# A change to a kernel

A Trainium2 kernel in Tile. Each change is traced through the code before it is run; then its result is given, and at the end why.

## The reference

~~~python
import numpy as np
def setup_inputs():
    B, S, D, K = 8, 4096, 512, 8
    return {
        "x": np.random.randn(B, S, D).astype(np.float32),
        "kernel": np.random.randn(K, D, D).astype(np.float32),
    }
def reference(x, kernel):
    B, S, D = x.shape
    K = kernel.shape[0]
    out = np.zeros_like(x)
    for k in range(K):
        if k == 0:
            shifted = x
        else:
            shifted = np.concatenate([np.zeros((B, k, D), dtype=np.float32), x[:, :-k, :]], axis=1)
        out += np.matmul(shifted, kernel[k])
    return out.astype(np.float32)
import numpy as _np_drawn
_drawn = setup_inputs
def setup_inputs():
    _np_drawn.random.seed(254267279)
    return _drawn()
~~~

## The kernel

This version passes the check below. Lines that stand in the diff are not repeated here, as marked.

~~~python
from contextlib import ExitStack
import concourse.bass as bass
import concourse.tile as tile
from concourse import bass_utils, mybir
# ... lines 5 to 10 stand in the diff
    tc: tile.TileContext,
    x: bass.AP,
    kernel: bass.AP,
    out: bass.AP,
):
    nc = tc.nc
    B, S, D = x.shape
    K = kernel.shape[0]
    P = 128
# ... lines 20 to 27 stand in the diff
    SUB = mybir.AluOpType.subtract
    MUL = mybir.AluOpType.mult
    PSUM = bass.MemoryType.PSUM
    xr = x.rearrange("b (g t) d -> (b g) t d", t=RUN)
    orr = out.rearrange("b (g t) d -> (b g) t d", t=RUN)
# ... lines 33 to 125 stand in the diff
            nc.tensor.matmul(pw[:, h], lhsT=zero[:, 0:P], rhs=zero, start=True, stop=True)
    def transpose_pe(name, k, src, t0, t1):
        o = pair(k).bitcast(bf).rearrange("p a (b d) -> p (a b) d", b=2)
        for t in range(t0, t1):
            for c in range(DC):
# ... lines 131 to 524 stand in the diff
    import numpy as _np
    import concourse.bacc as _bacc
    import concourse.tile as _tile
    from concourse import mybir as _mybir
    from concourse.bass_utils import run_bass_kernel_spmd as _run
    nc = _bacc.Bacc("TRN2", target_bir_lowering=False, num_devices=1)
    arrays, args = {}, []
    for name in _INS:
        a = _np.ascontiguousarray(inputs[name])
        if a.dtype.kind in "iu":
            a = a.astype(_np.int64)
        arrays[f"in_{name}_dram"] = a
        args.append(nc.dram_tensor(f"in_{name}_dram", a.shape, _mybir.dt.from_np(a.dtype), kind="ExternalInput").ap())
    for i, (shape, dtype) in enumerate(_OUTS):
        dt = _mybir.dt.from_np(_np.dtype(dtype))
        args.append(nc.dram_tensor(f"out_{i}_dram", shape, dt, kind="ExternalOutput").ap())
    with _tile.TileContext(nc) as tc:
        kernel_body(tc, *args)
    r = _run(nc, [arrays], core_ids=[0])
    got = tuple(r.results[0][f"out_{i}_dram"] for i in range(len(_OUTS)))
    return got[0]
~~~

## The check

Each version is built for the chip and then run in the instruction-level simulator with its race detector on. The run must end, and the outputs must be finite and agree with the reference within bounds. A version can fail by a data race, a semaphore race, a deadlock, NaN or inf, wrong values, a read of memory that it has not written, or a refusal by the build. The simulator fills memory that was never written with NaN and refuses most reads of bytes that still belong to an earlier tile. Tile gives a tile its slot at its first write; tiles of one tag take their slots in the order in which the code first writes them, while other ready work may be reordered; a deadlock over slots is found when the kernel is built.

## Change 1, to the kernel above

~~~diff
--- before.py
+++ after.py
@@ -5,6 +5,8 @@
 from concourse._compat import with_exitstack
 from concourse.masks import make_identity
 LO, HI, MID = 0, 1, 2
+H1, H0, MI, PL = 0, 1, 2, 3
+LEAF = (1, 2, 3, 4, 5, 6)
 @with_exitstack
 def kernel_body(
     ctx: ExitStack,
@@ -20,8 +22,9 @@
     DC = D // P
     RUN = B * S // P
     G = S // RUN
-    NIT = RUN // K
-    assert K == 8 and D == 512 and S % RUN == 0 and RUN % K == 0
+    HEAD, STEP, R = 2 * K, 12, 20
+    NB = (RUN - HEAD) // STEP
+    assert K == 8 and D == 512 and S % RUN == 0 and RUN == HEAD + NB * STEP
     bf = mybir.dt.bfloat16
     f32 = mybir.dt.float32
     ADD = mybir.AluOpType.add
@@ -33,93 +36,206 @@
     kr = kernel.rearrange("k (c p) d -> p c k d", p=P)
     wpool = ctx.enter_context(tc.tile_pool(name="w", bufs=1))
     spool = ctx.enter_context(tc.tile_pool(name="s", bufs=1))
-    xpool = ctx.enter_context(tc.tile_pool(name="x", bufs=2))
+    ypool = ctx.enter_context(tc.tile_pool(name="y", bufs=5))
+    dpool = ctx.enter_context(tc.tile_pool(name="xd", bufs=NB * STEP // 4, space=bass.MemoryType.DRAM))
+    ppool = ctx.enter_context(tc.tile_pool(name="p", bufs=1, space=PSUM))
     ctx.enter_context(tc.manual_schedule())
     W = {}
-    for a in (LO, HI, MID):
+    for a in (H1, H0, MI):
         for b_ in (LO, HI, MID):
             for c_ in (LO, HI, MID):
-                W[a, b_, c_] = wpool.tile([P, DC, D], bf, name=f"w{a}{b_}{c_}")
-    XT = spool.tile([P, K, D], bf, name="XT")
-    D4 = spool.tile([P, K, D], bf, name="D4")
-    D42 = spool.tile([P, K, D], bf, name="D42")
-    D421 = spool.tile([P, K, D], bf, name="D421")
-    D41 = spool.tile([P, 4, D], bf, name="D41")
-    D2 = spool.tile([P, 5, D], bf, name="D2")
-    D21 = spool.tile([P, 4, D], bf, name="D21")
-    D1 = spool.tile([P, 2, D], bf, name="D1")
-    F21 = spool.tile([P, 4, D], bf, name="F21")
-    F0 = spool.tile([P, D], bf, name="F0")
-    A1 = spool.tile([P, 2, D], bf, name="A1")
+                if a != H0 or b_ == MID or c_ != MID:
+                    W[a, b_, c_] = wpool.tile([P, DC, D], bf, name=f"w{a}{b_}{c_}")
+    WP = wpool.tile([P, 9 * DC, D], bf, name="w3")
+    for i, bc in enumerate(((MID, HI), (MID, LO), (MID, MID), (LO, MID), (HI, MID),
+                            (LO, HI), (HI, HI), (LO, LO), (HI, LO))):
+        W[(PL, *bc)] = WP[:, DC * i:DC * i + DC]
+    XR = spool.tile([P, R, D], bf, name="XR")
+    Z = spool.tile([P, 11, D], bf, name="Z")
+    SX = [spool.tile([P, 5, D], bf, name=f"S{i}") for i in range(2)]
+    F = spool.tile([P, 4, D], bf, name="F")
+    AX = [spool.tile([P, 2, D], bf, name=f"A{i}") for i in range(2)]
+    DT = spool.tile([P, D], f32, name="DT")
+    ident = spool.tile([P, P], bf, name="ident")
+    junk = spool.tile([P, 2], bf, name="junk")
+    def wide(z):
+        return z.bitcast(f32).rearrange("p (t b) d -> p t (b d)", b=2)
+    D4, D42, zero = WP[:, 0:8], Z[:, 0:8], Z[:, 10]
+    E4, T4, T42 = W[MI, MID, HI], W[MI, MID, LO], W[MI, MID, MID]
+    held = {(2, 1): F, (0, 0): WP[:, 12:16], (0, 1): WP[:, 16:20]}
     def tt(o, a, b, op):
         nc.vector.tensor_tensor(out=o, in0=a, in1=b, op=op)
-    def load(out, src):
-        nc.gpsimd.dma_start(out=out, in_=src)
-    xin = {}
-    def load_x(i, h):
-        xin[i, h] = xpool.tile([P, 4, D], bf, name="xin")
-        load(xin[i, h], xr[:, K * i + 4 * h:K * i + 4 * h + 4, :])
-    def transpose_x(i, h):
-        nc.sync.dma_start_transpose(
-            out=XT[:, 4 * h:4 * h + 4, :].rearrange("p j (c m) -> p (j c) m", m=P),
-            in_=xin[i, h].rearrange("p j d -> p (j d)"))
-    def pairs(z):
-        return z.rearrange("p (a b) d -> p a (b d)", b=2)
-    def prep_m():
-        tt(D1[:, 0:2], XT[:, 7::-7], XT[:, 0:2], ADD)
-        tt(pairs(D2[:, 1:5]), pairs(XT)[:, 3::-3], pairs(XT)[:, 0:2], ADD)
-    def prep_d27():
-        tt(D2[:, 0], XT[:, 5], XT[:, 7], ADD)
-    def prep_d21():
-        tt(D21[:, 0:4], D2[:, 0:4], D2[:, 1:5], ADD)
-    def prep_d4(h):
-        a, b = (XT[:, 4:8], XT[:, 0:4]) if h == LO else (XT[:, 0:4], XT[:, 4:8])
-        tt(D4[:, 4 * h:4 * h + 4], a, b, ADD)
-    def prep_d41(h):
-        if h == LO:
-            tt(D41[:, 0:2], D4[:, 7::-7], D4[:, 0:2], ADD)
-        else:
-            tt(D41[:, 2:4], D4[:, 3:5], D4[:, 4:6], ADD)
-    def prep_d42(h):
-        if h == LO:
-            tt(pairs(D42)[:, 0:2], pairs(D4)[:, 3::-3], pairs(D4)[:, 0:2], ADD)
-        else:
-            tt(D42[:, 4:8], D4[:, 2:6], D4[:, 4:8], ADD)
-    def prep_d421(h):
-        if h == LO:
-            tt(D421[:, 0:4:2], D42[:, 7:0:-6], D42[:, 0:4:2], ADD)
-            tt(D421[:, 1:4:2], D42[:, 0:4:2], D42[:, 1:4:2], ADD)
-        else:
-            tt(D421[:, 4:8], D42[:, 3:7], D42[:, 4:8], ADD)
-    ppool = ctx.enter_context(tc.tile_pool(name="p", bufs=1, space=PSUM))
     def pair(k):
         return ppool.tile([P, 2, D], f32, name=f"pp{k}")
-    H, HF = XT, D421.bitcast(f32).rearrange("p (t b) d -> p t (b d)", b=2)
-    nc.sync.dma_start(out=HF, in_=xr[:, RUN - 4:RUN, :])
-    load_x(0, 0)
-    zero = spool.tile([P, D], bf, name="zero")
-    nc.vector.memset(zero, 0.0)
-    U1 = zero
+    def load(o, src):
+        nc.gpsimd.dma_start(out=o, in_=src)
+    def rows(o, t, n):
+        load(o, xr[:, t:t + n, :])
+    def transpose(t, src):
+        o = place(t)
+        nc.sync.dma_start_transpose(
+            out=XR[:, o:o + 4, :].rearrange("p j (c m) -> p (j c) m", m=P),
+            in_=src.rearrange("p j d -> p (j d)"))
+    xd = {}
+    def load_x(t):
+        if t < RUN:
+            xd[t] = dpool.tile([P, 4, D], bf, name="xd")
+            rows(xd[t], t, 4)
+    def behind(z):
+        nc.gpsimd.tensor_copy(out=junk, in_=z[:, 0:2])
+    def transpose_x(t):
+        if t < RUN:
+            transpose(t, xd[t])
+    def place(t):
+        return (t + 4) % R
+    def product(bank, comp, w, start):
+        for c in range(DC):
+            nc.tensor.matmul(bank, lhsT=comp[:, c * P:(c + 1) * P], rhs=w[:, c, :],
+                             start=start and c == 0, stop=c == DC - 1,
+                             skip_group_check=True)
+    class Node:
+        def __init__(self, k, t, a, comps=None):
+            self.k, self.t, self.a, self.comps = k, t, a, comps
+            self.z, self.o = (XR, place(t - 3)) if k < 6 else (Z, 4 if a in (MI, H0) else 0)
+            self.leaf = k in LEAF or k >= 6 and a == H0
+            self.p = {}
+    def zsum(o, t0, t1, n, op):
+        done = 0
+        while done < n:
+            p0, p1 = place(t0 + done), place(t1 + done)
+            m = min(n - done, R - p0, R - p1)
+            tt(Z[:, o + done:o + done + m], XR[:, p0:p0 + m], XR[:, p1:p1 + m], op)
+            done += m
+    def node_z(n):
+        t = n.t
+        if n.a == PL:
+            zsum(0, t - 3, t + 1, 7, ADD)
+        elif n.a == MI:
+            zsum(4, t + 1, t - 3, 7, SUB)
+        elif n.a == H1:
+            zsum(0, t - 7, t + 1, 7, SUB)
+        else:
+            zsum(7, t, t + 8, 4, SUB)
+    def node_A(n):
+        tt(AX[n.k % 2], n.z[:, n.o + 2:n.o + 4], n.z[:, n.o + 3:n.o + 5], ADD)
+    def node_s(n):
+        tt(SX[n.k % 2], n.z[:, n.o:n.o + 5], n.z[:, n.o + 2:n.o + 7], ADD)
+    def node_F(n, b_):
+        if not n.leaf:
+            s = SX[n.k % 2]
+            tt(F[:, 2 * b_:2 * b_ + 2], s[:, 2 * b_:2 * b_ + 2], s[:, 2 * b_ + 1:2 * b_ + 3], ADD)
+    def comps(n):
+        s, a = SX[n.k % 2], AX[n.k % 2]
+        u, s = n.comps or (n.z[:, n.o + 3], [s[:, j] for j in range(5)])
+        return u, [a[:, 0], a[:, 1]], s, [F[:, j] for j in range(4)]
+    def node_a1(n):
+        n.q = pair(3)
+        u, a, _, _ = comps(n)
+        if n.leaf:
+            product(n.q[:, 1], u, W[n.a, MID, MID], True)
+            nc.scalar.mul(out=n.q[:, 0], in_=n.q[:, 1], mul=-1.0)
+        else:
+            product(n.q[:, 1], a[1], W[n.a, MID, HI], True)
+            nc.scalar.copy(out=n.q[:, 0], in_=n.q[:, 1])
+    def node_a0(n):
+        product(n.q[:, 0], comps(n)[1][0], W[n.a, MID, LO], False)
+    def node_u(n):
+        u, a, _, _ = comps(n)
+        if n.leaf:
+            product(n.q[:, 1], a[1], W[n.a, MID, HI], False)
+        else:
+            product(n.q[:, 1], u, W[n.a, MID, MID], False)
+    def node_seed(n, b_):
+        n.p[b_] = pair((2 * n.k + b_) % 3)
+        o, q = (n.p[b_], n.q) if n.leaf else (n.p[b_][:, 1], n.q[:, 1])
+        if b_ == LO:
+            nc.scalar.copy(out=o, in_=q)
+        else:
+            nc.scalar.mul(out=o, in_=q, mul=-1.0)
+    def node_dts(n):
+        if not n.leaf:
+            nc.scalar.copy(out=DT, in_=n.q[:, 0])
+    def node_v(n, b_):
+        if not n.leaf:
+            product(n.p[b_][:, 1], comps(n)[2][1 + 2 * b_], W[n.a, b_, MID], False)
+    def node_d(n, b_):
+        if n.leaf:
+            return
+        p = n.p[b_]
+        if b_ == LO:
+            tt(p[:, 0], DT, p[:, 1], SUB)
+        else:
+            nc.vector.scalar_tensor_tensor(out=p[:, 0], in0=p[:, 1], scalar=-1.0,
+                                           in1=DT, op0=MUL, op1=SUB)
+    def node_l(n, b_, j):
+        o = n.p[b_][:, j]
+        if n.leaf:
+            for c_ in (LO, HI):
+                product(o, comps(n)[2][2 * b_ + j + c_], W[n.a, b_, c_], False)
+        else:
+            product(o, comps(n)[3][2 * b_ + j], W[n.a, b_, j], False)
+    def store(t, y):
+        nc.sync.dma_start(out=orr[:, t:t + 2, :], in_=y)
+    first, cc, dd = {}, {}, {}
+    def y_tile():
+        return ypool.tile([P, 2, D], f32, name="y")
+    def node_y(n, b_, a):
+        y = first[n.t, a, b_]
+        tt(y, y, n.p[b_], ADD if a == H1 else SUB)
+    def store_first(t, a, b_):
+        store(t + 4 * a + 2 * b_, first[t, a, b_])
+    def node_e(n, b_):
+        p, t = n.p[b_], n.t + 2 * b_
+        if n.k < 4:
+            y = wide(held[n.k, b_]) if (n.k, b_) in held else y_tile()
+            nc.scalar.copy(out=y, in_=p)
+            first[n.t, n.a, b_] = y
+        elif n.k < 6:
+            node_y(n, b_, H1)
+            node_y(n, b_, H0)
+        elif n.a == PL:
+            cc[b_] = y_tile()
+            nc.scalar.mul(out=cc[b_], in_=p, mul=0.5)
+        elif n.a == MI:
+            dd[b_] = y_tile()
+            nc.vector.scalar_tensor_tensor(out=dd[b_], in0=p, scalar=-0.5,
+                                           in1=cc[b_], op0=MUL, op1=ADD)
+        elif n.a == H1:
+            y = y_tile()
+            tt(y, p, dd[b_], ADD)
+            store(t, y)
+        elif n.k == len(nodes) - 1 and b_ == HI:
+            for j, eng in enumerate((nc.scalar, nc.sync)):
+                tt(dd[b_][:, j], dd[b_][:, j], p[:, j], SUB)
+                eng.dma_start(out=orr[:, t + 8 + j, :], in_=dd[b_][:, j])
+        else:
+            tt(dd[b_], dd[b_], p, SUB)
+            store(t + 8, dd[b_])
+    def middle(n, b_):
+        nc.vector.scalar_tensor_tensor(out=cc[b_], in0=cc[b_], scalar=2.0,
+                                       in1=dd[b_], op0=MUL, op1=SUB)
+        store(n.t + 4 + 2 * b_, cc[b_])
     def load_w(tap):
         n = K - 1 - tap
         load(W[n >> 2, n >> 1 & 1, n & 1], kr[:, :, tap, :])
-    def mid(level, u, v):
-        if level == 0:
-            return W[MID, u, v], W[HI, u, v], W[LO, u, v]
-        if level == 1:
-            return W[u, MID, v], W[u, HI, v], W[u, LO, v]
-        return W[u, v, MID], W[u, v, LO], W[u, v, HI]
-    def mid_dve(*which):
-        o, u, v = mid(*which)
-        tt(o, u, v, SUB)
-    def mid_neg(u, v):
-        nc.scalar.mul(out=W[MID, u, v], in_=W[LO, u, v], mul=-1.0)
-    def mid_acc(u, v):
-        nc.gpsimd.dma_start(out=W[MID, u, v], in_=W[HI, u, v], accum_op=ADD)
-    load_w(4)
-    load(H[:, 1:4], xr[:, RUN - 7:RUN - 4, :])
-    ident = spool.tile([P, P], bf, name="ident")
-    make_identity(nc, ident)
+    def wsum(a, b_, c_):
+        o = W[a, b_, c_]
+        if a == MI and b_ != MID and c_ != MID:
+            tt(o, W[H0, b_, c_], W[H1, b_, c_], SUB)
+        elif b_ == c_ == MID:
+            tt(o, W[a, MID, LO], W[a, MID, HI], SUB)
+        elif b_ == MID:
+            tt(o, W[a, HI, c_], W[a, LO, c_], SUB)
+        else:
+            tt(o, W[a, b_, LO], W[a, b_, HI], SUB)
+    def plus(*which):
+        for b_, c_ in which:
+            tt(W[PL, b_, c_], W[H0, b_, c_], W[H1, b_, c_], ADD)
+    H, HF = XR[:, 8:16], wide(WP[:, 0:8])
+    XF = XR[:, 0:8]
+    xin = {(0, 0): WP[:, 12:16], (0, 4): WP[:, 16:20], (8, 0): W[PL, LO, LO], (8, 4): W[PL, HI, LO]}
+    def load_xin(t, h):
+        rows(xin[t, h], t + h, 4)
     bank = {}
     def fill(pw):
         for h in range(2):
@@ -131,394 +247,267 @@
                 nc.tensor.transpose(o[:, t - t0, c * P:(c + 1) * P], src[:, t, c * P:(c + 1) * P],
                                     ident)
         bank[name] = o[:, 0:t1 - t0]
-    for k in range(6):
-        fill(pair(k % 4))
-    XF = D42
-    def product(bank, comp, w, start):
-        for c in range(DC):
-            nc.tensor.matmul(bank, lhsT=comp[:, c * P:(c + 1) * P], rhs=w[:, c, :],
-                             start=start and c == 0, stop=c == DC - 1,
-                             skip_group_check=True)
-    mpool = ctx.enter_context(tc.tile_pool(name="m", bufs=2))
-    cpool = ctx.enter_context(tc.tile_pool(name="c", bufs=2))
-    fpool = ctx.enter_context(tc.tile_pool(name="f", bufs=2))
-    ypool = ctx.enter_context(tc.tile_pool(name="y", bufs=4))
-    class Node:
-        pass
-    def streams(i, a):
-        if a == MID and i == 0:
-            return (F0, [D1[:, 0], D1[:, 1]], [D2[:, 1], D2[:, 3]],
-                    [F21[:, j] for j in range(4)])
-        if (i, a) == (1, MID):
-            return (U1, [A1[:, 0], A1[:, 1]], [D21[:, 0], D21[:, 2]],
-                    [F21[:, j] for j in range(4)])
-        if a == MID:
-            return (XT[:, 0], [D1[:, 0], D1[:, 1]], [D2[:, 1], D2[:, 3]],
-                    [D21[:, j] for j in range(4)])
-        o = 4 * a
-        if (i, a) == (1, LO):
-            return (T4[:, 0], [D41[:, 0], D41[:, 1]], [T42[:, 0], T42[:, 2]],
-                    [D421[:, j] for j in range(4)])
-        if (i, a) == (1, HI):
-            return (D4[:, 4], [D41[:, 2], D41[:, 3]], [D42[:, 4], D42[:, 6]],
-                    [D421[:, j] for j in range(4)])
-        return (D4[:, o], [D41[:, 2 * a], D41[:, 2 * a + 1]], [D42[:, o], D42[:, o + 2]],
-                [D421[:, o + j] for j in range(4)])
-    def node_a1(k):
-        n = Node()
-        nodes.append(n)
-        n.k, (n.i, n.a) = k, order[k]
-        a = n.a
-        n.s = streams(n.i, a)
-        n.q = pair(3)
-        product(n.q[:, 1], n.s[1][1], W[a, MID, HI], True)
-        nc.scalar.copy(out=n.q[:, 0], in_=n.q[:, 1])
-        n.p = {}
-    def node_a0(n):
-        product(n.q[:, 0], n.s[1][0], W[n.a, MID, LO], False)
-    def node_u(n):
-        product(n.q[:, 1], n.s[0], W[n.a, MID, MID], False)
-    def node_seed(n, b_):
-        n.p[b_] = pair((2 * n.k + b_) % 3)
-        if b_ == LO:
-            nc.scalar.copy(out=n.p[b_][:, 1], in_=n.q[:, 1])
-        else:
-            nc.scalar.mul(out=n.p[b_][:, 1], in_=n.q[:, 1], mul=-1.0)
-    def node_dts(n):
-        n.dts = cpool.tile([P, D], f32, name="dts")
-        nc.scalar.copy(out=n.dts, in_=n.q[:, 0])
-    def node_v(n, b_):
-        product(n.p[b_][:, 1], n.s[2][b_], W[n.a, b_, MID], False)
-    def node_d(n, b_):
-        p = n.p[b_]
-        if b_ == LO:
-            tt(p[:, 0], n.dts, p[:, 1], SUB)
-        else:
-            nc.vector.scalar_tensor_tensor(out=p[:, 0], in0=p[:, 1], scalar=-1.0,
-                                           in1=n.dts, op0=MUL, op1=SUB)
-    ms = {}
-    def node_l(n, b_, j):
-        product(n.p[b_][:, j], n.s[3][2 * b_ + j], W[n.a, b_, j], False)
-    def store(i, a, b_, y):
-        t0 = K * i + 4 * a + 2 * b_
-        nc.sync.dma_start(out=orr[:, t0:t0 + 2, :], in_=y)
-    first = {}
-    def node_y(n, b_, a):
-        y = first[n.i, a, b_]
-        tt(y, y, n.p[b_], ADD if a == LO else SUB)
-    def node_e(n, b_):
-        p = n.p[b_]
-        if n.k < 4:
-            pool, name = ((mpool, "ms"), (ypool, "y"), (fpool, "f"), (ypool, "y"))[n.k]
-            y = pool.tile([P, 2, D], f32, name=name)
-            nc.scalar.copy(out=y, in_=p)
-            first[n.i, n.a, b_] = y
-        elif n.a == MID:
-            ms[b_] = mpool.tile([P, 2, D], f32, name="ms")
-            nc.scalar.copy(out=ms[b_], in_=p)
-        else:
-            y = ypool.tile([P, 2, D], f32, name="y")
-            if b_ == HI and n.k == len(order) - 1:
-                for j, eng in enumerate((nc.scalar, nc.sync)):
-                    tt(y[:, j], p[:, j], ms[b_][:, j], ADD if n.a == LO else SUB)
-                    eng.dma_start(out=orr[:, K * n.i + 4 * n.a + 2 * b_ + j, :], in_=y[:, j])
-            else:
-                tt(y, p, ms[b_], ADD if n.a == LO else SUB)
-                store(n.i, n.a, b_, y)
-    order = [(0, LO), (1, LO), (0, HI), (1, HI), (0, MID), (1, MID)]
-    order += [(i, a) for i in range(2, NIT) for a in (MID, LO, HI)]
-    nodes = [Node()]
-    n0 = nodes[0]
-    n0.k, (n0.i, n0.a) = 0, order[0]
-    n0.p = {0: pair(0), 1: pair(1)}
-    E4, T4, T42 = W[MID, MID, HI], W[MID, MID, LO], W[MID, MID, MID]
+    nodes = [
+        Node(0, 0, H1),
+        Node(1, 8, H1, (T4[:, 0], [D42[:, 7]] + [T42[:, j] for j in range(4)])),
+        Node(2, 0, H0, (D4[:, 4], [D42[:, j] for j in range(3, 8)])),
+        Node(3, 8, H0, (D4[:, 4], [D42[:, j] for j in range(3, 8)])),
+        Node(4, 0, MI), Node(5, 8, MI)]
+    nodes += [Node(6 + 4 * k + i, HEAD + STEP * k, a) for k in range(NB)
+              for i, a in enumerate((PL, MI, H1, H0))]
+    n0, n1, n2, n3, n4, n5, n6, n7 = nodes[:8]
     def direct(m, t):
         n = K // 2 - 1 - m
         product(n0.p[t // 2][:, t % 2], D4[:, t - m] if t >= m else E4[:, 4 + t - m],
-                W[LO, n >> 1, n & 1], m == 0)
-    C0, C1 = W[MID, HI, MID], W[MID, LO, MID]
+                W[H1, n >> 1, n & 1], m == 0)
     def to(z):
         return z.rearrange("p t (c m) -> p t c m", m=P)[:, :, :, 1:P]
     def prev(z):
         return z.rearrange("p t (c m) -> p t c m", m=P)[:, :, :, 0:P - 1]
     def first_run(z):
         nc.vector.memset(z[:, :, 0:D:G], 0.0)
+    X4, X8 = XR[:, 8:12], XR[:, 12:16]
+    def start_n0():
+        n0.p = {0: pair(0), 1: pair(1)}
+    nc.sync.dma_start(out=HF, in_=xr[:, RUN - 4:RUN, :])
     nc.scalar.copy(out=H[:, 4:6], in_=HF[:, 0:2])
+    load_w(6)
+    nc.vector.memset(zero, 0.0)
+    load_xin(0, 0)
+    for k in range(6):
+        fill(pair(k % 4))
     nc.scalar.copy(out=H[:, 6:8], in_=HF[:, 2:4])
-    n0.p = {0: pair(0), 1: pair(1)}
-    load_w(6)
+    fill(pair(2))
+    make_identity(nc, ident)
+    transpose_pe("h1", 0, H, 6, 8)
     transpose_pe("h0", 3, H, 4, 6)
-    transpose_pe("h1", 0, H, 6, 8)
-    fill(pair(2))
-    nc.scalar.copy(out=to(XF[:, 0:2]), in_=prev(bank["h0"]))
+    nc.scalar.copy(out=to(XF[:, 2:4]), in_=prev(bank["h1"]))
+    start_n0()
+    load_w(4)
     transpose_pe("x0", 2, xin[0, 0], 0, 2)
     nc.scalar.copy(out=XF[:, 4:6], in_=bank["x0"])
-    nc.scalar.copy(out=to(XF[:, 2:4]), in_=prev(bank["h1"]))
+    nc.scalar.copy(out=to(XF[:, 0:2]), in_=prev(bank["h0"]))
     fill(pair(2))
     first_run(XF[:, 0:2])
     tt(D4[:, 0:2], XF[:, 0:2], XF[:, 4:6], ADD)
     fill(pair(2))
+    rows(H[:, 1:4], RUN - 7, 3)
+    transpose_pe("he", 1, H, 1, 4)
+    transpose_pe("xb", 0, xin[0, 0], 2, 4)
     load_w(5)
-    transpose_pe("xb", 0, xin[0, 0], 2, 4)
+    direct(0, 0)
+    nc.vector.tensor_copy(out=XF[:, 6:8], in_=bank["xb"])
     first_run(XF[:, 2:4])
+    load_w(7)
+    load_xin(0, 4)
+    tt(D4[:, 2:4], XF[:, 2:4], XF[:, 6:8], ADD)
+    direct(0, 1)
+    direct(0, 2)
+    load_xin(8, 0)
+    load_w(2)
+    fill(pair(2))
+    tt(to(E4[:, 1:4]), prev(bank["he"]), to(XF[:, 1:4]), ADD)
+    first_run(E4[:, 1:4])
     fill(pair(3))
-    direct(0, 0)
-    transpose_pe("he", 1, H, 1, 4)
-    load_w(7)
-    load_x(0, 1)
-    nc.vector.tensor_copy(out=XF[:, 6:8], in_=bank["xb"])
-    tt(D2, XF[:, 1:6], XF[:, 3:8], ADD)
+    direct(0, 3)
+    direct(2, 0)
+    direct(1, 1)
+    wsum(H1, MID, HI)
+    direct(2, 2)
+    direct(3, 1)
+    direct(1, 3)
+    tt(D42[:, 3], D4[:, 1], D4[:, 3], ADD)
+    transpose_pe("x1", 2, xin[0, 4], 0, 4)
+    wsum(H1, MID, LO)
+    wsum(H1, MID, MID)
+    direct(3, 3)
+    nc.vector.tensor_copy(out=X4, in_=bank["x1"])
+    direct(3, 0)
+    tt(D4[:, 4:8], XF[:, 4:8], X4, ADD)
+    direct(2, 3)
+    plus((LO, HI))
+    transpose_pe("x2", 2, xin[8, 0], 0, 4)
+    nc.scalar.copy(out=X8[:, 0:2], in_=bank["x2"][:, 0:2])
+    direct(2, 1)
+    tt(AX[0], D4[:, 3:5], D4[:, 4:6], ADD)
+    nc.scalar.copy(out=X8[:, 2:4], in_=bank["x2"][:, 2:4])
+    tt(D42[:, 4:8], D4[:, 2:6], D4[:, 4:8], ADD)
+    direct(3, 2)
+    tt(T4, X4, X8, ADD)
+    direct(1, 0)
+    tt(AX[1][:, 0], D4[:, 7], T4[:, 0], ADD)
+    load_w(0)
+    load_w(1)
     fill(pair(2))
-    tt(D4[:, 2:4], XF[:, 2:4], XF[:, 6:8], ADD)
-    load_x(1, 0)
-    direct(0, 2)
-    tt(to(E4[:, 1:4]), prev(bank["he"]), to(XF[:, 1:4]), ADD)
-    load_w(2)
-    direct(2, 2)
-    direct(0, 3)
-    direct(0, 1)
-    nc.vector.tensor_copy(out=F0, in_=XF[:, 4])
-    direct(1, 1)
-    tt(D1, XF[:, 3:5], XF[:, 4:6], ADD)
-    mid_dve(1, LO, HI)
-    first_run(E4[:, 1:4])
-    mid_dve(2, LO, HI)
-    load_w(0)
-    direct(2, 0)
-    tt(F21, D2[:, 0:4], D2[:, 1:5], ADD)
-    direct(2, 3)
-    mid_dve(2, LO, LO)
-    mid_dve(1, LO, LO)
-    direct(1, 3)
-    mid_dve(2, LO, MID)
-    mid_neg(HI, LO)
-    direct(1, 0)
-    transpose_pe("x1", 2, xin[0, 1], 0, 4)
-    nc.vector.tensor_copy(out=XT[:, 4:8], in_=bank["x1"])
-    tt(D4[:, 4:8], XF[:, 4:8], XT[:, 4:8], ADD)
+    node_a1(n1)
+    load_w(3)
+    tt(AX[1][:, 1], T4[:, 0], T4[:, 1], ADD)
+    nc.scalar.copy(out=D4[:, 2:4], in_=T4[:, 2:4])
+    wsum(MI, HI, HI)
+    node_e(n0, 0)
+    wsum(MI, LO, HI)
+    load_xin(8, 4)
+    node_a0(n1)
+    node_u(n1)
+    node_seed(n1, 0)
+    tt(T42[:, 0:2], D4[:, 6:8], T4[:, 0:2], ADD)
     direct(1, 2)
-    nc.scalar.copy(out=C0[:, 0:2], in_=XT[:, 6:8])
-    prep_d42(HI)
-    tt(D42[:, 3], D4[:, 1], D4[:, 3], ADD)
-    direct(2, 1)
-    transpose_pe("x2", 2, xin[1, 0], 0, 4)
-    prep_d41(HI)
-    direct(3, 2)
-    nc.scalar.copy(out=XT[:, 0:2], in_=bank["x2"][:, 0:2])
-    direct(3, 3)
-    nc.scalar.copy(out=XT[:, 2:4], in_=bank["x2"][:, 2:4])
-    nc.scalar.copy(out=C1, in_=XT[:, 0:4])
-    tt(T4, XT[:, 4:8], XT[:, 0:4], ADD)
-    direct(3, 0)
-    direct(3, 1)
-    tt(D41[:, 1], T4[:, 0], T4[:, 1], ADD)
-    fill(pair(2))
-    node_a1(1)
-    tt(D41[:, 0], D4[:, 7], T4[:, 0], ADD)
-    tt(T42[:, 0:2], D4[:, 6:8], T4[:, 0:2], ADD)
-    load_w(3)
-    tt(D421[:, 0], D42[:, 7], T42[:, 0], ADD)
+    wsum(H0, MID, HI)
+    node_l(n1, 0, HI)
     tt(T42[:, 2:4], T4[:, 0:2], T4[:, 2:4], ADD)
-    mid_dve(1, HI, HI)
-    node_u(nodes[1])
-    node_e(nodes[0], 0)
-    prep_d27()
-    mid_dve(2, HI, LO)
-    load_w(1)
-    node_a0(nodes[1])
-    load_x(1, 1)
-    node_seed(nodes[1], 0)
-    node_v(nodes[1], 0)
-    node_dts(nodes[1])
-    load_x(2, 0)
-    tt(D421[:, 1:4], T42[:, 0:3], T42[:, 1:4], ADD)
-    load_x(2, 1)
-    node_d(nodes[1], 0)
-    node_seed(nodes[1], 1)
-    mid_dve(1, HI, LO)
-    node_v(nodes[1], 1)
-    mid_dve(2, HI, HI)
-    mid_dve(2, HI, MID)
-    node_e(nodes[0], 1)
-    node_l(nodes[1], 0, HI)
-    node_d(nodes[1], 1)
-    prep_d421(HI)
-    mid_acc(HI, LO)
-    node_a1(2)
-    node_l(nodes[1], 0, LO)
-    node_e(nodes[1], 0)
-    mid_dve(0, HI, HI)
-    transpose_x(1, 1)
-    node_a0(nodes[2])
-    node_u(nodes[2])
-    prep_d4(HI)
-    node_l(nodes[1], 1, LO)
-    nc.scalar.copy(out=D4[:, 2:4], in_=T4[:, 2:4])
-    node_l(nodes[1], 1, HI)
-    node_seed(nodes[2], 1)
-    node_seed(nodes[2], 0)
-    node_dts(nodes[2])
-    node_v(nodes[2], 0)
-    node_e(nodes[1], 1)
-    node_d(nodes[2], 0)
-    node_v(nodes[2], 1)
+    node_l(n1, 0, LO)
+    node_e(n0, 1)
+    wsum(H0, MID, LO)
+    node_seed(n1, 1)
+    node_e(n1, 0)
+    behind(W[PL, LO, LO][:, 0])
+    wsum(H0, MID, MID)
+    node_a1(n2)
+    nc.scalar.mul(out=W[MI, HI, LO], in_=W[H1, HI, LO], mul=-1.0)
+    node_l(n1, 1, LO)
+    node_s(n4)
+    transpose(12, xin[8, 4])
+    wsum(MI, MID, HI)
+    node_u(n2)
+    node_a0(n2)
+    node_seed(n2, 0)
+    node_l(n1, 1, HI)
+    node_l(n2, 0, LO)
     nc.scalar.copy(out=D42[:, 3], in_=T42[:, 3])
-    prep_d41(HI)
-    mid_dve(0, LO, LO)
-    nc.scalar.copy(out=U1, in_=XT[:, 0])
-    node_l(nodes[2], 0, HI)
-    node_a1(3)
-    node_l(nodes[2], 0, LO)
-    node_d(nodes[2], 1)
-    node_a0(nodes[3])
-    tt(D21[:, 0:2], C0[:, 0:2], C1[:, 0:2], ADD)
-    node_u(nodes[3])
-    node_e(nodes[2], 0)
-    prep_d42(HI)
-    mid_dve(0, LO, HI)
-    node_l(nodes[2], 1, LO)
-    node_seed(nodes[3], 0)
-    node_l(nodes[2], 1, HI)
-    node_seed(nodes[3], 1)
-    node_dts(nodes[3])
-    node_v(nodes[3], 1)
-    node_e(nodes[2], 1)
-    tt(A1[:, 0], C0[:, 1], C1[:, 0], ADD)
-    mid_dve(1, MID, HI)
-    tt(D421[:, 0:4], D42[:, 3:7], D42[:, 4:8], ADD)
-    node_v(nodes[3], 0)
-    node_d(nodes[3], 1)
-    node_d(nodes[3], 0)
-    node_a1(4)
-    node_l(nodes[3], 1, HI)
-    mid_dve(1, MID, LO)
-    node_l(nodes[3], 0, LO)
-    node_a0(nodes[4])
-    node_dts(nodes[4])
-    tt(D21[:, 2:4], C1[:, 0:2], C1[:, 2:4], ADD)
-    mid_dve(2, MID, MID)
-    tt(A1[:, 1], C1[:, 0], C1[:, 1], ADD)
-    transpose_x(2, 0)
-    mid_dve(2, MID, LO)
-    node_l(nodes[3], 0, HI)
-    node_e(nodes[3], 0)
-    node_u(nodes[4])
-    node_seed(nodes[4], 0)
-    mid_dve(2, MID, HI)
-    node_l(nodes[3], 1, LO)
-    node_seed(nodes[4], 1)
-    node_e(nodes[3], 1)
-    node_v(nodes[4], 0)
-    node_d(nodes[4], 0)
-    node_v(nodes[4], 1)
-    node_a1(5)
-    node_l(nodes[4], 0, HI)
-    node_l(nodes[4], 0, LO)
-    node_u(nodes[5])
-    prep_m()
-    node_d(nodes[4], 1)
-    node_y(nodes[4], 0, LO)
-    node_l(nodes[4], 1, LO)
-    tt(F21[:, 0], D2[:, 0], D21[:, 0], ADD)
-    node_y(nodes[4], 0, HI)
-    node_a0(nodes[5])
-    load_x(3, 0)
-    prep_d4(LO)
-    node_seed(nodes[5], 0)
-    node_l(nodes[4], 1, HI)
-    node_dts(nodes[5])
-    node_v(nodes[5], 0)
-    prep_d27()
-    node_seed(nodes[5], 1)
-    node_y(nodes[4], 1, LO)
-    node_d(nodes[5], 0)
-    node_v(nodes[5], 1)
-    node_a1(6)
-    tt(F21[:, 1], D21[:, 0], D21[:, 1], ADD)
-    store(0, LO, 0, first[0, LO, 0])
-    node_d(nodes[5], 1)
-    store(0, HI, 0, first[0, HI, 0])
-    load_x(3, 1)
-    node_y(nodes[4], 1, HI)
-    node_l(nodes[5], 0, LO)
-    node_a0(nodes[6])
-    transpose_x(2, 1)
-    node_l(nodes[5], 0, HI)
-    store(0, LO, 1, first[0, LO, 1])
-    node_u(nodes[6])
-    tt(F21[:, 2:4], D21[:, 1:3], D21[:, 2:4], ADD)
-    prep_d41(LO)
-    node_l(nodes[5], 1, HI)
-    node_l(nodes[5], 1, LO)
-    node_seed(nodes[6], 0)
-    store(0, HI, 1, first[0, HI, 1])
-    node_y(nodes[5], 0, HI)
-    node_y(nodes[5], 0, LO)
-    node_seed(nodes[6], 1)
-    tt(D21[:, 0:2], D2[:, 0:2], D2[:, 1:3], ADD)
-    node_v(nodes[6], 0)
-    node_y(nodes[5], 1, HI)
-    node_dts(nodes[6])
-    store(1, LO, 0, first[1, LO, 0])
-    node_d(nodes[6], 0)
-    node_y(nodes[5], 1, LO)
-    node_v(nodes[6], 1)
-    node_d(nodes[6], 1)
-    store(1, HI, 0, first[1, HI, 0])
-    tt(D21[:, 2:4], D2[:, 2:4], D2[:, 3:5], ADD)
-    prep_d42(LO)
-    store(1, HI, 1, first[1, HI, 1])
-    prep_d4(HI)
-    store(1, LO, 1, first[1, LO, 1])
-    node_a1(7)
-    for k, (i, a) in enumerate(order):
-        if k < 6:
-            continue
+    node_seed(n2, 1)
+    tt(D4[:, 4:8], X8, XR[:, 16:20], ADD)
+    node_A(n4)
+    node_l(n2, 0, HI)
+    node_a1(n3)
+    wsum(MI, LO, LO)
+    nc.gpsimd.dma_start(out=W[MI, HI, LO], in_=W[H0, HI, LO], accum_op=ADD)
+    load_x(24)
+    tt(AX[1], D4[:, 3:5], D4[:, 4:6], ADD)
+    wsum(MI, HI, MID)
+    node_e(n1, 1)
+    node_s(n5)
+    node_l(n2, 1, LO)
+    node_a0(n3)
+    node_u(n3)
+    load_x(16)
+    node_e(n2, 0)
+    node_l(n2, 1, HI)
+    tt(D42[:, 4:8], D4[:, 2:6], D4[:, 4:8], ADD)
+    load_x(20)
+    node_seed(n3, 1)
+    node_seed(n3, 0)
+    node_l(n3, 0, LO)
+    load_x(28)
+    wsum(MI, MID, LO)
+    wsum(MI, MID, MID)
+    node_l(n3, 0, HI)
+    node_a1(n4)
+    plus((LO, LO))
+    node_A(n5)
+    node_l(n3, 1, LO)
+    transpose_x(16)
+    node_e(n2, 1)
+    plus((MID, HI))
+    node_a0(n4)
+    plus((MID, MID))
+    transpose_x(20)
+    plus((MID, LO))
+    node_u(n4)
+    node_seed(n4, 0)
+    node_l(n3, 1, HI)
+    node_e(n3, 0)
+    node_seed(n4, 1)
+    node_l(n4, 0, HI)
+    node_a1(n5)
+    transpose_x(24)
+    load_x(40)
+    node_l(n4, 1, HI)
+    plus((HI, LO))
+    node_l(n4, 0, LO)
+    load_x(48)
+    node_z(n6)
+    node_a0(n5)
+    node_u(n5)
+    node_e(n3, 1)
+    node_l(n4, 1, LO)
+    node_y(n4, 0, H0)
+    node_y(n4, 0, H1)
+    node_seed(n5, 0)
+    node_l(n5, 0, LO)
+    store_first(0, H1, 0)
+    node_A(n6)
+    node_l(n5, 0, HI)
+    load_x(36)
+    node_y(n4, 1, H1)
+    store_first(0, H0, 0)
+    node_s(n6)
+    node_z(n7)
+    node_y(n4, 1, H0)
+    node_seed(n5, 1)
+    node_a1(n6)
+    node_y(n5, 0, H1)
+    node_l(n5, 1, LO)
+    node_a0(n6)
+    load_x(44)
+    node_y(n5, 0, H0)
+    node_u(n6)
+    node_l(n5, 1, HI)
+    store_first(0, H1, 1)
+    store_first(0, H0, 1)
+    node_A(n7)
+    wsum(MI, LO, MID)
+    node_y(n5, 1, H1)
+    load_x(32)
+    store_first(8, H1, 0)
+    store_first(8, H0, 0)
+    plus((HI, HI))
+    node_seed(n6, 0)
+    store_first(8, H1, 1)
+    node_y(n5, 1, H0)
+    node_seed(n6, 1)
+    node_a1(n7)
+    store_first(8, H0, 1)
+    later = {6: ((H1, LO, MID),), 7: ((H1, HI, MID),), 8: ((PL, LO, MID),), 9: ((PL, HI, MID),)}
+    SLOT = {
+        PL: "s l00 F1 a0 l01 u l11 e0 s0 s1 dt F0 z x A v0 d0 v1 d1 l10 a1 e1",
+        MI: "l00 s F1 a0 l01 u l11 e0 s0 s1 dt F0 z x A v0 d0 v1 d1 l10 a1 e1",
+        H1: "l00 s F1 a0 l01 u l11 e0 s0 s1 dt F0 z x A g0 v0 d0 v1 d1 l10 e1",
+        H0: "l00 s F1 b1 l01 a0 u l11 e0 s0 s1 dt F0 z x A g1 v0 d0 v1 d1 l10 a1 e1",
+    }
+    for k in range(6, len(nodes)):
         cur = nodes[k]
-        more = i + 1 < NIT
-        if a == MID and more:
-            transpose_x(i + 1, 0)
-        node_l(cur, 0, LO)
-        node_l(cur, 0, HI)
-        nxt = nodes[k + 1] if k + 1 < len(order) else None
-        if nxt:
-            node_a0(nxt)
-            node_u(nxt)
-        node_l(cur, 1, LO)
-        node_e(cur, 0)
-        if nxt:
-            node_seed(nxt, 0)
-            node_seed(nxt, 1)
-            node_dts(nxt)
-        if a == MID:
-            prep_d421(LO)
-            prep_d41(HI)
-        elif a == LO:
-            if more:
-                prep_m()
-            prep_d421(HI)
-        elif more:
-            prep_d41(LO)
-            prep_d42(LO)
-            prep_d21()
-        if nxt:
-            for b_ in range(2):
-                node_v(nxt, b_)
-                node_d(nxt, b_)
-        if a == MID:
-            prep_d42(HI)
-            prep_d27()
-        elif more:
-            prep_d4(LO if a == LO else HI)
-        node_l(cur, 1, HI)
-        if k + 2 < len(order):
-            node_a1(k + 2)
-        node_e(cur, 1)
-        if a == LO and more:
-            transpose_x(i + 1, 1)
-            if i + 2 < NIT:
-                load_x(i + 2, 0)
-                load_x(i + 2, 1)
+        nxt = nodes[k + 1] if k + 1 < len(nodes) else None
+        two = nodes[k + 2] if k + 2 < len(nodes) else None
+        def moves():
+            if two and two.a == H1:
+                transpose_x(two.t + 12)
+                transpose_x(two.t + 16)
+            elif two and two.a == H0:
+                transpose_x(two.t + 20)
+            elif two and two.a == PL and two.t + 2 * STEP < RUN:
+                behind(AX[cur.k % 2][:, 1])
+                for t in range(two.t + 2 * STEP, two.t + 3 * STEP, 4):
+                    load_x(t)
+        acts = {
+            "F1": (cur, lambda: node_F(cur, 1)), "F0": (nxt, lambda: node_F(nxt, 0)),
+            "s": (nxt, lambda: node_s(nxt)), "z": (two, lambda: node_z(two)), "A": (two, lambda: node_A(two)),
+            "l00": (cur, lambda: node_l(cur, 0, LO)), "l01": (cur, lambda: node_l(cur, 0, HI)),
+            "l10": (cur, lambda: node_l(cur, 1, LO)), "l11": (cur, lambda: node_l(cur, 1, HI)),
+            "a0": (nxt, lambda: node_a0(nxt)), "u": (nxt, lambda: node_u(nxt)),
+            "a1": (two, lambda: node_a1(two)), "b1": (nxt, lambda: node_a1(nxt)),
+            "s0": (nxt, lambda: node_seed(nxt, 0)), "s1": (nxt, lambda: node_seed(nxt, 1)),
+            "dt": (nxt, lambda: node_dts(nxt)),
+            "v0": (nxt, lambda: node_v(nxt, 0)), "v1": (nxt, lambda: node_v(nxt, 1)),
+            "d0": (nxt, lambda: node_d(nxt, 0)), "d1": (nxt, lambda: node_d(nxt, 1)),
+            "e0": (cur, lambda: node_e(cur, 0)), "e1": (cur, lambda: node_e(cur, 1)),
+            "x": (cur, moves), "g0": (cur, lambda: middle(cur, 0)), "g1": (cur, lambda: middle(cur, 1)),
+        }
+        for abc in later.get(k, ()):
+            wsum(*abc)
+        for name in SLOT[cur.a].split():
+            there, act = acts[name]
+            if there:
+                act()
 _INS = ['x', 'kernel']
 _OUTS = [((8, 4096, 512), 'float32')]
 def kernel(**inputs):
~~~

### Trace

1. The diff, in order.
   - Constants: keys H1, H0, MI, PL; HEAD=16, STEP=12, R=20, NB=20.
   - Pools: y has 5 buffers, "xd" is a DRAM pool with 60, and m, c, f, x are gone.
   - Tiles: 25 W tiles, WP of 36 rows, ring XR, Z, SX, F, AX, DT, junk.
   - Aliases: D4, HF, xin and held live in WP; D42 and zero in Z; E4, T4, T42 in W[MI,MID,*].
   - Nodes: a leaf form is added; `node_z`, `node_e` and `middle` form 12 outputs from 4 nodes.
   - The prologue is reordered, and a SLOT table drives the loop. PSUM tags pp0 to pp3 stay.

2. Space, per partition. W takes 25·4096=102400, WP 36864, XR 20480, Z 11264, SX 10240, F 4096, AX 4096, DT 2048, ident 256, junk 32 after padding, y 20480. The sum is 212256. The Trainium skill's SBUF page gives 224 KiB less 16 KiB, about 208 KiB, so about 600 bytes remain. The old tiles add up to 212224. The two missing weights, W[H0,LO,MID] and W[H0,HI,MID], are read only by a non-leaf H0 node, and every H0 node is a leaf.

3. Algebra. Let d0..d3 be the windows starting at t-7, t-3, t+1, t+5. PL gives cc=(d1+d2)(H0+H1)/2. MI gives p=(d2-d1)(H0-H1), and dd=cc-p/2=d1·H0+d2·H1. The H1 node adds (d0-d2)H1, giving block 0. `middle` forms 2cc-dd=cc+p/2, giving block 1. The H0 node subtracts (d1-d3)H0 from dd, giving d2·H1+d3·H0, block 2. H0 writes only Z[7:11]; Z[4:7] still holds x(t-3..t-1)-x(t+5..t+7) from H1's Z[0:7], exactly what is needed. Leaf: q1=MM·z3+MH(z3+z4) and q0=-MM·z3+ML(z2+z3), with MM=ML-MH. Both are right, and the seeds carry +q and -q.

4. Does Z get overwritten too soon? In the prologue `node_z(n7)` writes Z[4:11] before `node_u(n6)`. n6 is a leaf, so its u step reads AX; its Z[3] went into a1, and Z[3] is outside the write anyway. A and s of n6 precede it. In the slots, "s" precedes "z": H1 writes 0..6 after MI's s, and MI's u is Z[7]; H0 writes 7..10 while H1's u is Z[3]; PL writes 0..6 after H0's s. `zero`=Z[10] is last used in a fill long before n7. D42's last reader, `node_l(n3, 1, HI)`, stands before `node_z(n6)`.

5. Ring, with place(t)=(t+4)%20. `transpose_x(20)` overwrites XR[4:8] before `node_u(n4)`. Is x0 lost? n4 is in LEAF, so XR[4] was consumed by `node_a1(n4)`, and `node_s(n4)`, `node_A(n4)` also precede. x24 goes to 8..11; n5's centre is 12 and its s and A are done. At k=6, z of n8 reads x9..x15 and x17..x23; then x28 and x32 go to 12..19. At k=7, H0 reads x16..19 and x24..27 before x36 goes to 0..3. Node 10 (t=28) needs x25..35, all present. The last t=244 reads up to x255. zsum splits at the wrap.

6. DRAM loads. The prologue covers 16, 20, ..., 48, nine tiles. At k=8 `two.t`=28 loads 52, 56, 60; the last, two.t=220, loads 244, 248, 252. That is 60 tiles, each written before its transpose. All transposes go out on sync, one stream.

7. Prologue values. All 16 `direct` calls occur once; m=0 comes first for each t, and both pairs complete before their `node_e`. D4[2:4] is overwritten by T4[2:4] before `direct(1, 2)`, but that call reads D4[1]. D42[3]=T42[3] is written after `node_l(n2, 0, LO)`, the only n2 reader of s[0]. D4[4:8] is rewritten after `node_a1(n2)`, D42[4:8] after `node_l(n2, 1, HI)`. n1's list, D42[7] then T42[0..3], equals D5+D7, D6+D8, and so on. `plus` over WP[0:8] comes after `node_a1(n3)` and the D42 and AX sums. W[PL,HI,LO] is written after `transpose(12, ...)`, W[PL,LO,LO] after x2.

8. Weights. W[MI,HI,LO] is -H1 from ScalarE, then a GpSimd accumulate of H0, then read by wsum(MI,HI,MID) and (MI,MID,LO); Tile orders these on the same tile. The `later` sums for H1 stand at k=6 and 7, first needed in slot 7; those for PL at 8 and 9, needed in slot 9. Their rows WP[12:20] held `first[0, H1, *]`, stored earlier.

9. PSUM bits. The Trainium skill's PSUM page says a 2-byte transpose clears a bank's bits. Tags: pp3 held h0 and gets `fill(pair(3))`; pp2 held x0, x1, x2 and is filled before n1; pp0 and pp1 held xb and he and are restarted by `direct` with m=0, which sets all 512 columns. So start=False products add onto the ScalarE and VectorE seeds.

10. PSUM slots. Seed (k,1) needs pair index 2k-2, node k-1's b=0, evacuated by e0, which stands before s1. In the prologue: n3 seed 0 follows `node_e(n1, 1)`; n4 seed 1 follows `node_e(n3, 0)`; n5 seed 1 follows both `node_y(n4, 0, ...)`; n6 seed 1 follows both y of n5, b=0. Each a1 on pp3 follows the previous node's second seed or dt. `direct(0, 0)` waits for the xb tile, whose reader is a later VectorE copy; that copy reads only the transpose, and nothing before it on VectorE waits for `direct(0, 0)`, so no cycle arises. `direct(0, 2)` waits likewise on E4's sum, which reads he and XF only, and nothing before it on VectorE waits for `direct(0, 2)`.

11. The y slots. The first five tiles are n1's two, n2's one and n3's two, all stored before cc0 of n6. Per step: cc0, cc1, dd0, dd1, yA, yB. yA is stored in "e0" and "g0" stores cc0, both before "e1", so yB finds a freed slot. Before the next cc0, yB is stored by H1's e1, dd0 by H0's e0, cc1 by "g1" and dd1 by H0's e1, so the next tiles find freed slots. `middle` reads dd[b] before H0 modifies it.

12. F, SX, AX, DT. F0(nxt) follows l01 of cur; F1 follows the earlier l10. SX and AX alternate by k%2, and A(two) writes cur's AX after its use. F as `held[2,1]` is stored before the first node_F, in slot 6. DT is rewritten only after both d of the previous node.

13. Forecast. The riskiest new access is the ring overwrite at `transpose_x(20)` before `node_u(n4)`, closed by the leaf branch `product(n.q[:, 1], u, W[n.a, MID, MID], True)` in `node_a1`. What remains is the bf16 rounding of the PL and MI sums against unprinted bounds, with weights halved on evacuation, and the margin of about 600 bytes. Neither shows a fault, so a pass is expected.

Verdict before the run: it passes the check (chance of passing: 87 in 100).

### Result

The version passed the check. It also gave the right result on a Trainium2 chip.

## Why change 1 passed

A near version gave wrong values:

~~~text
output 0 (8, 4096, 512): relative error 2.162e-01 (under 2e-2 is asked for); farthest at (1, 1554, 24): 241.329345703125 for -137.3751220703125
~~~

From that version to this one (the hunks that bear on the fault; 6 others are left out):

~~~diff
--- before.py
+++ after.py
@@ -278,184 +268,204 @@
         nc.vector.memset(z[:, :, 0:D:G], 0.0)
     X4, X8 = XR[:, 8:12], XR[:, 12:16]
+    def start_n0():
+        n0.p = {0: pair(0), 1: pair(1)}
+    nc.sync.dma_start(out=HF, in_=xr[:, RUN - 4:RUN, :])
     nc.scalar.copy(out=H[:, 4:6], in_=HF[:, 0:2])
+    load_w(6)
+    nc.vector.memset(zero, 0.0)
+    load_xin(0, 0)
+    for k in range(6):
+        fill(pair(k % 4))
     nc.scalar.copy(out=H[:, 6:8], in_=HF[:, 2:4])
-    load_w(6)
+    fill(pair(2))
+    make_identity(nc, ident)
+    transpose_pe("h1", 0, H, 6, 8)
     transpose_pe("h0", 3, H, 4, 6)
-    transpose_pe("h1", 0, H, 6, 8)
-    fill(pair(2))
-    nc.scalar.copy(out=to(XF[:, 0:2]), in_=prev(bank["h0"]))
+    nc.scalar.copy(out=to(XF[:, 2:4]), in_=prev(bank["h1"]))
+    start_n0()
+    load_w(4)
     transpose_pe("x0", 2, xin[0, 0], 0, 2)
     nc.scalar.copy(out=XF[:, 4:6], in_=bank["x0"])
-    nc.scalar.copy(out=to(XF[:, 2:4]), in_=prev(bank["h1"]))
+    nc.scalar.copy(out=to(XF[:, 0:2]), in_=prev(bank["h0"]))
     fill(pair(2))
     first_run(XF[:, 0:2])
     tt(D4[:, 0:2], XF[:, 0:2], XF[:, 4:6], ADD)
     fill(pair(2))
+    rows(H[:, 1:4], RUN - 7, 3)
+    transpose_pe("he", 1, H, 1, 4)
+    transpose_pe("xb", 0, xin[0, 0], 2, 4)
     load_w(5)
-    transpose_pe("xb", 0, xin[0, 0], 2, 4)
+    direct(0, 0)
+    nc.vector.tensor_copy(out=XF[:, 6:8], in_=bank["xb"])
     first_run(XF[:, 2:4])
-    fill(pair(3))
-    direct(0, 0)
-    transpose_pe("he", 1, H, 1, 4)
     load_w(7)
     load_xin(0, 4)
-    nc.vector.tensor_copy(out=XF[:, 6:8], in_=bank["xb"])
+    tt(D4[:, 2:4], XF[:, 2:4], XF[:, 6:8], ADD)
+    direct(0, 1)
+    direct(0, 2)
+    load_xin(8, 0)
+    load_w(2)
     fill(pair(2))
-    tt(D4[:, 2:4], XF[:, 2:4], XF[:, 6:8], ADD)
-    load_xin(8, 0)
-    direct(0, 2)
     tt(to(E4[:, 1:4]), prev(bank["he"]), to(XF[:, 1:4]), ADD)
-    load_w(2)
-    direct(2, 2)
+    first_run(E4[:, 1:4])
+    fill(pair(3))
     direct(0, 3)
-    direct(0, 1)
+    direct(2, 0)
     direct(1, 1)
     wsum(H1, MID, HI)
-    first_run(E4[:, 1:4])
+    direct(2, 2)
+    direct(3, 1)
+    direct(1, 3)
+    tt(D42[:, 3], D4[:, 1], D4[:, 3], ADD)
+    transpose_pe("x1", 2, xin[0, 4], 0, 4)
+    wsum(H1, MID, LO)
+    wsum(H1, MID, MID)
+    direct(3, 3)
+    nc.vector.tensor_copy(out=X4, in_=bank["x1"])
+    direct(3, 0)
+    tt(D4[:, 4:8], XF[:, 4:8], X4, ADD)
+    direct(2, 3)
+    plus((LO, HI))
+    transpose_pe("x2", 2, xin[8, 0], 0, 4)
+    nc.scalar.copy(out=X8[:, 0:2], in_=bank["x2"][:, 0:2])
+    direct(2, 1)
+    tt(AX[0], D4[:, 3:5], D4[:, 4:6], ADD)
+    nc.scalar.copy(out=X8[:, 2:4], in_=bank["x2"][:, 2:4])
+    tt(D42[:, 4:8], D4[:, 2:6], D4[:, 4:8], ADD)
+    direct(3, 2)
+    tt(T4, X4, X8, ADD)
+    direct(1, 0)
+    tt(AX[1][:, 0], D4[:, 7], T4[:, 0], ADD)
     load_w(0)
-    direct(2, 0)
-    direct(2, 3)
-    node_s(n4)
-    wsum(H1, MID, LO)
-    direct(1, 3)
-    wsum(H1, MID, MID)
-    nc.scalar.mul(out=W[MI, HI, LO], in_=W[H1, HI, LO], mul=-1.0)
-    direct(1, 0)
-    transpose_pe("x1", 2, xin[0, 4], 0, 4)
-    nc.vector.tensor_copy(out=X4, in_=bank["x1"])
-    tt(D4[:, 4:8], XF[:, 4:8], X4, ADD)
-    direct(1, 2)
-    tt(D42[:, 4:8], D4[:, 2:6], D4[:, 4:8], ADD)
-    tt(D42[:, 3], D4[:, 1], D4[:, 3], ADD)
-    direct(2, 1)
-    transpose_pe("x2", 2, xin[8, 0], 0, 4)
-    direct(3, 2)
-    nc.scalar.copy(out=X8[:, 0:2], in_=bank["x2"][:, 0:2])
-    direct(3, 3)
-    nc.scalar.copy(out=X8[:, 2:4], in_=bank["x2"][:, 2:4])
-    tt(T4, X4, X8, ADD)
-    direct(3, 0)
-    direct(3, 1)
-    tt(AX[1][:, 1], T4[:, 0], T4[:, 1], ADD)
+    load_w(1)
     fill(pair(2))
     node_a1(n1)
-    tt(AX[1][:, 0], D4[:, 7], T4[:, 0], ADD)
-    plus((LO, HI))
     load_w(3)
+    tt(AX[1][:, 1], T4[:, 0], T4[:, 1], ADD)
+    nc.scalar.copy(out=D4[:, 2:4], in_=T4[:, 2:4])
+    wsum(MI, HI, HI)
+    node_e(n0, 0)
+    wsum(MI, LO, HI)
+    load_xin(8, 4)
+    node_a0(n1)
+    node_u(n1)
+    node_seed(n1, 0)
     tt(T42[:, 0:2], D4[:, 6:8], T4[:, 0:2], ADD)
+    direct(1, 2)
+    wsum(H0, MID, HI)
+    node_l(n1, 0, HI)
     tt(T42[:, 2:4], T4[:, 0:2], T4[:, 2:4], ADD)
-    node_u(n1)
-    node_a0(n1)
-    node_e(n0, 0)
-    wsum(H0, MID, HI)
-    load_w(1)
-    load_xin(8, 4)
-    node_seed(n1, 0)
+    node_l(n1, 0, LO)
     node_e(n0, 1)
+    wsum(H0, MID, LO)
     node_seed(n1, 1)
-    load_x(0)
-    tt(AX[0], D4[:, 3:5], D4[:, 4:6], ADD)
-    plus((HI, HI))
-    wsum(MI, HI, HI)
-    wsum(MI, LO, HI)
-    node_l(n1, 0, HI)
-    node_l(n1, 0, LO)
-    plus((LO, LO))
+    node_e(n1, 0)
+    behind(W[PL, LO, LO][:, 0])
+    wsum(H0, MID, MID)
+    node_a1(n2)
+    nc.scalar.mul(out=W[MI, HI, LO], in_=W[H1, HI, LO], mul=-1.0)
+    node_l(n1, 1, LO)
+    node_s(n4)
+    transpose(12, xin[8, 4])
+    wsum(MI, MID, HI)
+    node_u(n2)
+    node_a0(n2)
+    node_seed(n2, 0)
+    node_l(n1, 1, HI)
+    node_l(n2, 0, LO)
+    nc.scalar.copy(out=D42[:, 3], in_=T42[:, 3])
+    node_seed(n2, 1)
+    tt(D4[:, 4:8], X8, XR[:, 16:20], ADD)
+    node_A(n4)
+    node_l(n2, 0, HI)
+    node_a1(n3)
     wsum(MI, LO, LO)
-    wsum(H0, MID, LO)
-    wsum(H0, MID, MID)
-    node_e(n1, 0)
     nc.gpsimd.dma_start(out=W[MI, HI, LO], in_=W[H0, HI, LO], accum_op=ADD)
-    node_a1(n2)
-    node_l(n1, 1, LO)
-    plus((HI, LO))
-    transpose(12, xin[8, 4])
-    node_a0(n2)
-    node_u(n2)
-    node_l(n1, 1, HI)
-    node_seed(n2, 0)
-    node_seed(n2, 1)
+    load_x(24)
+    tt(AX[1], D4[:, 3:5], D4[:, 4:6], ADD)
+    wsum(MI, HI, MID)
     node_e(n1, 1)
-    node_l(n2, 0, HI)
-    node_l(n2, 0, LO)
-    nc.scalar.copy(out=D4[:, 2:4], in_=T4[:, 2:4])
-    tt(D4[:, 4:8], X8, XR[:, 16:20], ADD)
-    tt(AX[1], D4[:, 3:5], D4[:, 4:6], ADD)
-    node_a1(n3)
-    node_e(n2, 0)
+    node_s(n5)
+    node_l(n2, 1, LO)
     node_a0(n3)
     node_u(n3)
-    node_l(n2, 1, LO)
+    load_x(16)
+    node_e(n2, 0)
+    node_l(n2, 1, HI)
+    tt(D42[:, 4:8], D4[:, 2:6], D4[:, 4:8], ADD)
+    load_x(20)
+    node_seed(n3, 1)
     node_seed(n3, 0)
-    node_seed(n3, 1)
-    node_l(n2, 1, HI)
-    node_e(n2, 1)
-    nc.scalar.copy(out=D42[:, 3], in_=T42[:, 3])
-    tt(D42[:, 4:8], D4[:, 2:6], D4[:, 4:8], ADD)
-    node_A(n4)
-    wsum(MI, MID, HI)
+    node_l(n3, 0, LO)
+    load_x(28)
     wsum(MI, MID, LO)
     wsum(MI, MID, MID)
     node_l(n3, 0, HI)
-    node_l(n3, 0, LO)
+    node_a1(n4)
+    plus((LO, LO))
+    node_A(n5)
+    node_l(n3, 1, LO)
     transpose_x(16)
+    node_e(n2, 1)
+    plus((MID, HI))
+    node_a0(n4)
+    plus((MID, MID))
+    transpose_x(20)
+    plus((MID, LO))
+    node_u(n4)
+    node_seed(n4, 0)
+    node_l(n3, 1, HI)
     node_e(n3, 0)
-    node_a1(n4)
-    node_a0(n4)
-    node_u(n4)
-    node_l(n3, 1, LO)
-    transpose_x(20)
-    node_A(n5)
-    node_s(n5)
-    node_seed(n4, 0)
     node_seed(n4, 1)
-    node_l(n3, 1, HI)
-    node_e(n3, 1)
-    plus((MID, HI), (MID, LO), (MID, MID))
     node_l(n4, 0, HI)
-    node_l(n4, 0, LO)
-    node_y(n4, 0, H1)
-    node_y(n4, 0, H0)
     node_a1(n5)
     transpose_x(24)
-    store_first(0, H1, 0)
-    store_first(0, H0, 0)
+    load_x(40)
+    node_l(n4, 1, HI)
+    plus((HI, LO))
+    node_l(n4, 0, LO)
+    load_x(48)
+    node_z(n6)
     node_a0(n5)
     node_u(n5)
+    node_e(n3, 1)
     node_l(n4, 1, LO)
-    node_z(n6)
+    node_y(n4, 0, H0)
+    node_y(n4, 0, H1)
+    node_seed(n5, 0)
+    node_l(n5, 0, LO)
+    store_first(0, H1, 0)
     node_A(n6)
-    node_seed(n5, 0)
+    node_l(n5, 0, HI)
+    load_x(36)
+    node_y(n4, 1, H1)
+    store_first(0, H0, 0)
+    node_s(n6)
+    node_z(n7)
+    node_y(n4, 1, H0)
     node_seed(n5, 1)
-    node_l(n4, 1, HI)
-    node_y(n4, 1, H1)
-    node_y(n4, 1, H0)
+    node_a1(n6)
+    node_y(n5, 0, H1)
+    node_l(n5, 1, LO)
+    node_a0(n6)
+    load_x(44)
+    node_y(n5, 0, H0)
+    node_u(n6)
+    node_l(n5, 1, HI)
     store_first(0, H1, 1)
     store_first(0, H0, 1)
-    node_l(n5, 0, HI)
-    node_l(n5, 0, LO)
-    node_s(n6)
-    node_a1(n6)
-    node_a0(n6)
-    node_u(n6)
-    node_l(n5, 1, LO)
-    node_y(n5, 0, H1)
-    node_y(n5, 0, H0)
+    node_A(n7)
+    wsum(MI, LO, MID)
+    node_y(n5, 1, H1)
+    load_x(32)
     store_first(8, H1, 0)
     store_first(8, H0, 0)
-    node_z(n7)
-    node_A(n7)
-    load_x(1, AX[1][:, 1])
-    node_l(n5, 1, HI)
+    plus((HI, HI))
     node_seed(n6, 0)
+    store_first(8, H1, 1)
+    node_y(n5, 1, H0)
     node_seed(n6, 1)
     node_a1(n7)
-    node_y(n5, 1, H1)
-    node_y(n5, 1, H0)
-    store_first(8, H1, 1)
     store_first(8, H0, 1)
-    wsum(MI, LO, MID)
-    wsum(MI, HI, MID)
-    load_x(2, W[MI, HI, MID][:, 0])
     later = {6: ((H1, LO, MID),), 7: ((H1, HI, MID),), 8: ((PL, LO, MID),), 9: ((PL, HI, MID),)}
     SLOT = {
~~~

`xin` places x rows 12 to 15 in `W[PL, HI, LO]`, the tile that `plus((HI, LO))` later fills with a weight sum. The load `load_xin(8, 4)` and its only reader, `transpose(12, xin[8, 4])`, must both stand before that `plus`. In this version the transpose stands after `node_s(n4)`, and `plus((HI, LO))` comes only after `node_l(n4, 1, HI)`.

The near version had `plus((HI, LO))` directly before `transpose(12, xin[8, 4])`. Its ring rows for x12 to x15 therefore received W[H0,HI,LO]+W[H1,HI,LO]. Those bytes were written and every access was ordered, so the fault shows as finite wrong values.

The message fits. Position 1554 mod 256 is 18, and output 18 reads x11 to x18. Four of 256 rows are corrupt. If x and weights have variance 1, the error variance is (1+2)/64, so about 0.2165 is predicted against 2.162e-01. The message names no line, so the cause is read from the diff, but the number pins it well.

The deciding rule comes from the code: for two names of slices of one tile, here `xin[8, 4]` and `W[PL, HI, LO]` in `WP`, Tile keeps conflicting accesses in the order in which the code writes them, and that order decides which value each read sees.

The trace in hindsight. Step 7 decided it: "W[PL,HI,LO] is written after `transpose(12, ...)`" is exactly the order that the near version broke. Two phrases are loose and decide nothing: step 1 puts all of `held` in WP, though `held[2, 1]` is F, as step 12 says; and step 13 speaks of weights halved on evacuation, though `node_e` scales the product p by 0.5 and no weight is halved. Step 13 ranked a different access as riskiest, the ring overwrite at `transpose_x(20)`; that one does hold, since XR[4] feeds `node_a1(n4)` first. The result settles step 13's two open doubts, the bf16 rounding against unprinted bounds and the roughly 600 bytes left of about 208 KiB. No step rested on left-out lines.

To carry over. When a prologue parks input rows in a weight tile under a second name and its statements are reordered, check for each alias that the last read under the old name stands before the first write under the new one.
